# A change to a kernel

A Trainium2 kernel in raw Bass. Each change is traced through the code before it is run; then its result is given, and at the end why.

## The inputs

From the reference program:

~~~python
D_MODEL = 1024
BATCH = 1
SEQ = 256
DEPTH = 2
N_MIXERS = 2
N_META = 16
D_FF = 2816
CONV_WIDTH = 3
HEAD_DIM = 64
V_DIM = 2 * HEAD_DIM
N_HEADS = D_MODEL // (2 * HEAD_DIM)
ROT_DIM = HEAD_DIM // 4
ROPE_THETA = 500000.0
Q_BLOCK = 128
FRONT_PAD = Q_BLOCK - N_META
N_CONV_LAYERS = (DEPTH + N_MIXERS - 1) // N_MIXERS
N_ATTN_LAYERS = DEPTH // N_MIXERS
NORM_EPS = 1e-6
SUBLN_EPS = 1e-5
NEG_INF = -1e30
DEPTH_2 = 1
HEAD_DIM_2 = 128
DSA_HEADS = 4
MOBA_HEADS = 4
IDX_HEADS = 8
IDX_DIM = 64
DSA_TOPK_MAX = 256
MOBA_BLOCK = 256
MOBA_TOPK = 3
D_FF_2 = -(-8 * D_MODEL // 768) * 256
ROPE_THETA_2 = 10000.0
EPS = 1e-6
NEG = -1e30
DSA_Q_BLOCK = 128
MOBA_Q_BLOCK = 32
DSA_W = DSA_HEADS * HEAD_DIM_2
MOBA_W = MOBA_HEADS * HEAD_DIM_2
IN_SIZES = (DSA_W, DSA_W, DSA_W, IDX_HEADS * IDX_DIM, IDX_DIM, IDX_HEADS,
            MOBA_W, MOBA_W, MOBA_W, D_MODEL, D_MODEL)
IN_W = sum(IN_SIZES)
N_MOD = 6
_drawn_inputs = setup_inputs
def setup_inputs(seed=0):
    out = dict(first_inputs(seed))
    for name, value in second_inputs(seed + 1).items():
        if name != "x":
            out[name + "_2"] = value
    return out
def setup_inputs(seed=0):
    import zlib
    import numpy as np
    out = dict(_drawn_inputs(seed))
    spreads = {}
    factors = {'attn_subln_g': 4.648,
     'ln_ffn2': 3.121,
     'b_mod_2': 3.16,
     'g_mix_norm_2': 8.0,
     'g_ffn_norm_2': 6.875,
     'g_q_dsa_2': 8.0,
     'g_k_dsa_2': 8.0,
     'g_q_moba_2': 8.0,
     'g_k_moba_2': 8.0}
    for name, (base, spread) in spreads.items():
        noise = np.random.default_rng([zlib.crc32(name.encode()), seed]).standard_normal(out[name].shape)
        drawn = base * np.exp(spread * noise) if base else spread * noise
        out[name] = __import__('jax').numpy.asarray(drawn.astype(out[name].dtype))
    for name, factor in factors.items():
        out[name] = (out[name] * factor).astype(out[name].dtype)
    return out
~~~

## The kernel

This version passes the check below. Parts that the changes do not touch are left out, as marked.

~~~python
import math
from contextlib import ExitStack
import numpy as np
import concourse.bass as bass
from concourse import mybir
F32, F32R, BF16 = mybir.dt.float32, mybir.dt.float32r, mybir.dt.bfloat16
ACT = mybir.ActivationFunctionType
ALU = mybir.AluOpType
AX = mybir.AxisListType
P = 128
D = 1024
KT = D // P
SEQ, META = 256, 16
TOK = SEQ + META
# ... lines 15 to 18 left out
GROUP = 4
# ... lines 20 to 48 left out
class Stage:
    def __init__(self, plan, name, units, tiles, tokens, k_outer, quad_banks=False, tail=False):
        self.name, self.units, self.tiles, self.T = name, units, tiles, tokens
        self.cols = SEQ + 2 if name == "gate_up" and plan["u"] > N_SHIFTED else tokens
        self.u0, self.t0 = plan["u"], plan["t"]
# ... lines 54 to 66 left out
        for n in range(units):
# ... lines 68 to 80 left out
            if last:
                done += 8 if k_outer else GROUP
# ... lines 83 to 86 left out
    def evicted(self, t):
        return t - self.e_shift
    def tile(self, g):
        if self.name != "w_in":
            return self.t0 + GROUP * g
        return self.t0 + GROUP * (g + 1 if g == 0 else g + 1 - ROW_GROUPS)
    def bank(self, t):
        first = 2 * GROUP if self.name == "w_in" else GROUP
        return (t - self.t0) % 4 if self.quad and t >= self.t0 + first else (t + self.shift) % 8
def build(nc, w_units, mod_units, x_in, vectors, constants, tables2, out):
    ctx = ExitStack()
    with ctx:
# ... lines 99 to 107 left out
        for layer in range(2):
# ... lines 109 to 115 left out
            else:
                stage("qkv", "qkv", 12, 24, TOK, False, True)
# ... lines 118 to 121 left out
        plan["shift"] = GROUP
# ... lines 123 to 131 left out
        for key, n_silu, n_event, n_tiles, x in (
                (("up", 0), 11, 11, FT, 8), ("conv_in", 0, 4, 8, 8), (("up", 1), 11, 11, FT, 8),
                (("up", 2), 11, 11, FT, 8), ("qkv", 0, 4, 8, 8), (("up", 3), 11, 11, FT, 8),
# ... lines 135 to 155 left out
        qk1 = at("qk1", free1 + 4 * TOK * 4, [P, 2, 4, TOK])
# ... lines 157 to 160 left out
        KB = 1024
# ... lines 162 to 168 left out
        gates = at("gates", 32 * KB, [P, 16, SEQ])
# ... lines 170 to 226 left out
        ps = ctx.enter_context(nc.psum_tensor("ps", [P, 8, 512], F32))
# ... lines 228 to 233 left out
        S = {n: sem(n) for n in (
            "hi_ready", "lo_ready", "hi_piece", "lo_piece", "eps_ready", "lam_product", "warm_ready", "warmed", "weights_used", "tile_done", "tile_evicted",
# ... lines 236 to 254 left out
        QK_GROUP, V_GROUP = (0, 2, 3, 5), (1, 4)
        ROW_BANKS = ((0, 1), (2, 3))
# ... lines 257 to 302 left out
        def _(gp):
# ... lines 304 to 307 left out
            for u in range(MOD_UNITS):
# ... lines 309 to 312 left out
                if u == 3 * MOD_PER:
                    gp.wait_ge(S["x_ready"], X0["qkv"] + 1)
# ... lines 315 to 324 left out
        def _(pe):
            c = Count()
            def three_pass(dst, slot, col, hi, lo, start, stop):
                wh, wl = w_hi[:, slot, col:col + P], w_lo[:, slot, col:col + P]
                pe.matmul(dst, wh, hi, start=start, stop=False)
                pe.matmul(dst, wh, lo, start=False, stop=False)
                return pe.matmul(dst, wl, hi, start=False, stop=stop)
            def hi_passes(dst, slot, col, hi):
                pe.matmul(dst, w_hi[:, slot, col:col + P], hi, start=True, stop=False)
                pe.matmul(dst, w_lo[:, slot, col:col + P], hi, start=False, stop=False)
            def wait_bank(st, t, shift=0):
                n = st.evicted(t - (3 if st.quad else 7))
                if t < st.t0 + 8:
                    if st.after_tail:
                        return
                    if st.first_fresh:
                        n = st.evicted(st.t0)
                elif st.name == "w_in" and t < st.t0 + 3 * GROUP:
                    m = t - st.t0 - 2 * GROUP
                    rows_free(ROW_GROUPS - 2 + m // 2, m % 2)
                    return
                pe.wait_ge(S["tile_evicted"], n + shift)
# ... lines 347 to 355 left out
            def group(st, g, xs, i=0, x_base=None, bank_busy=None, between=None, halves=(0, 1)):
                for half in halves:
# ... lines 358 to 361 left out
                    for kk in range(4):
                        k = 4 * half + kk
                        hi_first = x_base is not None and k == 0 and st.u0 > 0
                        if hi_first:
                            pe.wait_ge(S["x_hi_ready"], x_base + 1)
                            for m in range(GROUP):
# ... lines 368 to 378 left out
                        if hi_first:
                            for m in range(GROUP):
# ... lines 381 to 383 left out
                        for m in range(0 if not hi_first else GROUP, GROUP):
# ... lines 385 to 389 left out
                            ins = three_pass(ps[:, st.bank(t), 0:st.cols], u % RING, (kk * GROUP + m) * P,
# ... lines 391 to 398 left out
            def paired(st, g, xs, bank_busy=None, between=None, halves=(0, 1)):
                for half in halves:
                    u = st.u0 + 2 * g + half + (1 if st.name == "w_in" else 0)
                    pe.wait_ge(S["lo_ready"], u + 1)
                    for n in range(8):
                        kk, pair = n % 4, n // 4
                        k = 4 * half + kk
                        for m in (2 * pair, 2 * pair + 1):
# ... lines 407 to 411 left out
                            ins = three_pass(ps[:, st.bank(t), 0:st.cols], u % RING, (kk * GROUP + m) * P,
# ... lines 413 to 515 left out
            def second_group(st, part, jobs=None):
# ... lines 517 to 519 left out
                for n in range(8):
                    k, pair = n % 4, n // 4
                    for m in (2 * pair, 2 * pair + 1):
                        t = st.t0 + GROUP + m
# ... lines 524 to 526 left out
                        ins = three_pass(ps[:, st.bank(t), 0:st.cols], u % RING, (k * GROUP + m) * P,
# ... lines 528 to 535 left out
                        for job in jobs.get(n // 2, ()):
                            job()
                ins.then_inc(S["weights_used"], 1)
                (paired if st.quad else group)(st, 1, (x_hi, x_lo), between=jobs, halves=(1,))
            def first_groups(st, x_base, part=None):
                group_0(st, x_base, part)
                second_group(st, part)
            def gate_up(n, x_base, part=None):
                st = stages["up", n]
                first_groups(st, x_base, part)
                with pe.Fori(0, 4) as i:
                    group(st, 2, (x_hi, x_lo), i)
                    group(st, 3, (x_hi, x_lo), i)
                group(st, 10, (x_hi, x_lo))
            pe.wait_ge(S["warm_ready"], 1)
            for n in range(WARM):
                ins = pe.matmul(ps[:, 0, 0:TOK], ident_b[:, :], mask[:, :], start=True, stop=True)
            ins.then_inc(S["warmed"], 1)
            gate_up(0, 0)
            k_outer(stages["down", 0], (a_hi, a_lo), A0["up", 0])
            conv = stages["conv_in"]
            stats(stages["down", 0], conv)
            first_groups(conv, X0["conv_in"], 0)
            with pe.Fori(0, 2) as i:
                group(conv, 2, (x_hi, x_lo), i)
                group(conv, 3, (x_hi, x_lo), i)
            k_outer(stages["conv_out"], (a_hi, a_lo), A0["conv_in"])
            stats(stages["conv_out"], stages["up", 1])
            gate_up(1, X0["up", 1])
            k_outer(stages["down", 1], (a_hi, a_lo), A0["up", 1])
            stats(stages["down", 1], stages["up", 2])
            gate_up(2, X0["up", 2], 1)
            k_outer(stages["down", 2], (a_hi, a_lo), A0["up", 2])
            qkv = stages["qkv"]
            stats(stages["down", 2], qkv)
            def bank7_free():
                for name, n in (("v_stored", c.now("turned")), ("rotation_read", c.now("rotated")),
                                ("head_std", c.now("head_sums")), ("act_in_ready", I0["qkv"] + c.now("head_spread"))):
                    if n:
                        pe.wait_ge(S[name], n)
            def turn(g, w):
                at_token = (0, META, META + P)[w]
                bank7_free()
                pe.wait_ge(S["tile_evicted"], qkv.evicted(qkv.t0 + GROUP * (V_GROUP[g] + 1)))
                for m in range(4):
                    ins = pe.transpose(ps[:, 7, m * P:(m + 1) * P], v1_T[:, m, at_token:at_token + P], ident)
                ins.then_inc(S["turned"], 1)
                c.up("turned")
            def rot(g, m, bank=7):
                if g == 0 and m == 0:
                    pe.wait_ge(rope1_loaded, 32)
                if bank == 7:
# ... lines 588 to 594 stand in the diff
                g, j, qt = s // 4, s // 2 % 2, s % 2
                n = META + P * (qt + 1)
                pe.wait_ge(S["qk_ready"], 4 * g + 2 + 2 * j)
                if s:
                    pe.wait_ge(S["probs_ready"], 2 * s)
                at_q = META + P * qt
                for comp in range(2):
                    rows = slice(64 * comp, 64 * comp + 64)
                    pe.matmul(ps[:, 4 + comp, 0:n], qk1[rows, g % 2, j, at_q:at_q + P],
                              qk1[rows, g % 2, 2 + j, 0:n], start=True, stop=False)
                for comp in range(2):
                    ins = pe.matmul(ps[:, 4 + comp, n - P:n], ident_b[:, :], mask[:, TOK - P:TOK], start=False, stop=True)
                ins.then_inc(S["scored"], 1)
                c.up("scored")
            def turn_p(s):
                pe.wait_ge(S["weights_ready"], c.up("weights_ready"))
                if s:
                    pe.wait_ge(S["head_sq"], s)
                for w, at_key in enumerate((0, META, META + P)[:s % 2 + 2]):
                    ins = pe.transpose(ps[:, 6, w * P:(w + 1) * P], pair_b[:, 0, at_key:at_key + P], ident)
                ins.then_inc(S["p_turned"], 1)
                c.up("p_turned")
            def values(s):
                pe.wait_ge(S["pT_ready"], s + 1)
                n = s % 2 + 2
                pe.wait_ge(S["v_stored"], 3 * (s // 8) + n)
                for w in range(n):
                    ins = pe.matmul(ps[:, 6, 3 * P:4 * P], v1[:, w, s // 2, :], pT1[:, w, :],
                                    start=w == 0, stop=w == n - 1)
                ins.then_inc(S["pv_done"], 1)
                c.up("pv_done")
            def head_sums(squares, bank, columns=range(8), last=7):
                for n in columns:
                    ins = pe.matmul(ps[:, bank, n:n + 1], squares[:, n // 2, (n % 2) * P:(n % 2) * P + P], ones[:, 0:1],
                                    start=True, stop=True)
                if columns[-1] == last:
                    ins.then_inc(S["head_sums"], 1)
                    c.up("head_sums")
            def head_spread(heads, banks):
                pe.wait_ge(S["head_columns"], c.now("head_sums"))
                for h, bank in zip(heads, (b for b in banks for _ in range(2))):
                    for half in range(2):
                        n = 2 * h + half
                        ins = pe.matmul(ps[:, bank, (n % 4) * P:(n % 4) * P + P],
                                        head_col[:, 8 + n:9 + n].broadcast_to([P, P]), ident, start=True, stop=True)
                ins.then_inc(S["head_spread"], 1)
                c.up("head_spread")
            def subln_sums(half, columns=range(8), last=7):
                bank7_free()
                pe.wait_ge(S["head_sq"], 8 * half + columns[-1] + 1)
                c.n["head_sq"] = 8 * half + columns[-1] + 1
                head_sums(f, 7, columns, last)
# ... lines 647 to 651 left out
            group_0(qkv, X0["qkv"], 2)
            second_group(qkv, 2, {
                1: [lambda: rot(0, 0)], 2: [lambda: rot(0, 2)], 3: [lambda: rot(0, 1)], 4: [lambda: rot(0, 3)],
                7: [lambda: scores(0)]})
            paired(qkv, 2, xs, between={
# ... lines 657 to 662 left out
            paired(qkv, 3, xs, between={
# ... lines 664 to 667 left out
            paired(qkv, 4, xs, between={
# ... lines 669 to 674 left out
            paired(qkv, 5, xs, between={
# ... lines 676 to 687 left out
            def early_slab(k):
                pe.wait_ge(S["tile_evicted"], attn_out.evicted(attn_out.t0))
                slab(attn_out, a_in, A0["qkv"], k // 2, k % 2, early)
            def late_tile(i):
# ... lines 692 to 698 left out
                else:
                    pe.wait_ge(S["act_in_ready"], I0["qkv"] + 4)
# ... lines 701 to 706 left out
            def last_unit():
                u = attn_out.u0 + 3
                pe.wait_ge(S["lo_ready"], u + 1)
                for m in range(8):
                    for k in (6, 7):
                        if m == 0:
                            pe.wait_ge(S["a_ready"], A0["qkv"] + k + 1)
# ... lines 714 to 776 left out
            def key_and_weights():
                pe.wait_ge(S["tile_evicted"], w_in.evicted(w_in.t0 + GROUP))
# ... lines 779 to 788 left out
            def rotate_qi(r):
                pe.wait_ge(S["tile_evicted"], w_in.evicted(w_in.t0 + GROUP * 2))
# ... lines 791 to 803 left out
            def turn_tab(n):
                bank7_free()
                pe.wait_ge(S["tab_scaled"], n + 1)
                for comp in range(2):
                    for qt in range(2):
                        at_col = (2 * comp + qt) * P
                        ins = pe.transpose(ps[:, 7, at_col:at_col + P], gates[:, 2 * n + comp, qt * P:(qt + 1) * P], ident)
# ... lines 811 to 819 left out
            def rows(j, between):
                for half in range(2):
# ... lines 822 to 826 left out
                    for n, (kk, qt) in enumerate(order):
                        k = 4 * half + kk
                        wh, wl = (w[:, u % RING, 4 * P * kk:4 * P * (kk + 1)] for w in (w_hi, w_lo))
                        if k == 0 and j == 0:
                            pe.wait_ge(S["tile_evicted"], w_in.evicted(w_in.t0 + GROUP))
# ... lines 832 to 837 left out
                        dst = ps[:, ROW_BANKS[j % 2][qt], :]
                        xh, xl = (x[:, k, qt * P:(qt + 1) * P] for x in (x_hi, x_lo))
                        pe.matmul(dst, xh, wh, start=k == 0, stop=False)
                        pe.matmul(dst, xl, wh, start=False, stop=False)
                        ins = pe.matmul(dst, xh, wl, start=False, stop=k == KT - 1)
# ... lines 843 to 849 left out
            def first_gates(between):
                u = w_in.u0 + 15
                pe.wait_ge(S["lo_ready"], u + 1)
                for n in range(8):
                    k, pair = n % 4, n // 4
                    for m in (2 * pair, 2 * pair + 1):
# ... lines 856 to 858 left out
                        ins = three_pass(ps[:, w_in.bank(t), 0:SEQ], u % RING, (k * GROUP + m) * P,
# ... lines 860 to 864 left out
            def scores2(s):
                which, pair, qt = s // 4, s // 2 % 2, s % 2
# ... lines 867 to 874 left out
                for comp in range(2):
                    head = 2 * pair + comp
# ... lines 877 to 892 left out
            def values2(s):
                which, pair, n = s // 4, s // 2 % 2, s % 2 + 1
# ... lines 895 to 898 left out
                for comp in range(2):
                    for kt in range(n):
                        ins = pe.matmul(ps[:, 7, comp * P:comp * P + P], v[:, kt, 2 * pair + comp, :],
# ... lines 902 to 939 left out
        def _(dve):
# ... lines 941 to 950 left out
            def split_to(u_end):
                while nxt[0] < min(u_end, n_units):
                    if quarters[0]:
                        low_piece(4 - quarters[0])
                    else:
                        low_part(nxt[0])
                        nxt[0] += 1
# ... lines 958 to 968 left out
            def low_half():
                low_piece(2 if quarters[0] % 2 == 0 else 1)
            def bcast(row, T, n=2):
                return row[:, 0:T].unsqueeze(1).broadcast_to([P, n, T])
            def gated_eviction(n, g, i=0):
                st = stages["up", n]
                T, t, e = st.T, st.t0 + GROUP * g, E0["up", n] + g
# ... lines 976 to 981 left out
                dve.tensor_tensor(gate, ps[:, b:b + 2, 0:C], bcast(rstd, C), ALU.mult).then_inc(S["tile_evicted"], 2)
                dve.wait_ge(S["tile_done"], t + 4 + 8 * i)
                dve.tensor_tensor(up, ps[:, b + 2:b + 4, 0:C], bcast(rstd, C), ALU.mult).then_inc(S["tile_evicted"], 2)
                dve.wait_ge(S["tile_evicted"], st.evicted(t + 4) + 8 * i)
# ... lines 986 to 998 left out
            def gate_up(n):
                st = stages["up", n]
                for g in range(2):
                    split_to(st.u0 + 2 * g + 5)
                    gated_eviction(n, g)
                split_to(st.u0 + 9)
# ... lines 1005 to 1039 left out
            def down(n, mod_work=iter(())):
                st = stages["down", n]
                for n, u in enumerate(range(nxt[0], end_of(st) + 1)):
                    if n in (0, 1, 3, 4, 6, 7):
                        next(mod_work, None)
                    split_to(u + 1)
# ... lines 1046 to 1068 left out
            def tail(st, gain, nx, next_gain, shift=None, normed=True):
                T = st.T
                off = TOK - T
                split_to(nx.u0 + (1 if st is stages["attn_out"] else 2))
# ... lines 1073 to 1090 left out
            def update_and_prepare(T, off, gain, next_gain, shift, normed, nx, update=True, spread=None, src=None, between=None):
# ... lines 1092 to 1096 left out
                for m in range(8 + 2):
# ... lines 1098 to 1107 left out
                    if update and m < 8:
                        if normed:
                            scaled = pair_a[:, m % 2, 0:T]
                            dve.wait_ge(S["vec_chain"], n_v + m + 1)
                        else:
                            scaled = ps[:, src.bank(src.t0 + m), 0:T]
                            dve.wait_ge(S["tile_done"], src.t0 + m + 1)
                        dve.scalar_tensor_tensor(h[:, m, off:off + T], scaled, gain[:, m:m + 1], h[:, m, off:off + T],
# ... lines 1116 to 1148 left out
            def before_evictions(nx, part=None):
                split_to(nx.u0 + 4)
                root(nx.T, between=lambda: split_to(nx.u0 + 5))
# ... lines 1152 to 1157 left out
                split_to(nx.u0 + 5)
# ... lines 1159 to 1198 left out
            split_to(3)
# ... lines 1200 to 1208 left out
            split_to(4)
# ... lines 1210 to 1217 left out
            before_evictions(conv, part=0)
            for g in range(6):
                split_to(conv.u0 + 2 * g + 5)
                t = conv.t0 + GROUP * g
                b = t % 8
                if g < 4:
                    for q, dst in enumerate((pair_a, pair_b)):
                        dve.wait_ge(S["tile_done"], t + 2 + 2 * q)
                        dve.tensor_tensor(dst[:, :, :], ps[:, b + 2 * q:b + 2 * q + 2, 0:TOK], bcast(rstd, TOK),
                                          ALU.mult).then_inc(S["tile_evicted"], 2)
                    dve.wait_ge(S["tile_evicted"], conv.evicted(t + 4))
                    chain(dve.tensor_tensor(pair_a[:, :, :], pair_a[:, :, :], pair_b[:, :, :], ALU.mult))
                    taps = [V_CONV + 8 * j + 2 * g for j in range(3)]
                    for back in range(3):
                        for m in range(2):
                            y, w = f[:, 2 * g + m, back:TOK], vec[:, taps[2 - back] + m:taps[2 - back] + m + 1]
                            if back == 0:
                                ins = dve.tensor_scalar(y, pair_a[:, m, :], w, None, ALU.mult)
                            else:
                                ins = dve.scalar_tensor_tensor(y, pair_a[:, m, 0:TOK - back], w, y, ALU.mult, ALU.add)
                            if m == 0:
                                ins.then_inc(S["vec_chain"], 1)
                                c.up("vec_chain")
                            else:
                                chain(ins)
                else:
                    for q, dst in enumerate((pair_a, pair_b)):
                        k = 4 * (g - 4) + 2 * q
                        e = E0["conv_in"] + 2 * (g - 4) + q
                        dve.wait_ge(S["tile_done"], t + 2 + 2 * q)
                        if g == 5:
                            dve.wait_ge(S["a_ready"], A0["conv_in"] + 2 * q + 2)
                        dve.tensor_tensor(dst[:, :, :], ps[:, b + 2 * q:b + 2 * q + 2, 0:TOK], bcast(rstd, TOK),
                                          ALU.mult).then_inc(S["tile_evicted"], 2)
                        dve.wait_ge(S["tile_evicted"], conv.evicted(t + 2 + 2 * q))
                        dve.tensor_tensor(dst[:, :, :], dst[:, :, :], f[:, k:k + 2, :], ALU.mult)\
                           .then_inc(S["act_in_ready"], 1)
                    for q, src in enumerate((pair_a, pair_b)):
                        k = 4 * (g - 4) + 2 * q
                        dve.wait_ge(S["a_hi_ready"], E0["conv_in"] + 2 * (g - 4) + q + 1)
                        dve.tensor_tensor(a_lo[:, k:k + 2, 0:TOK], src[:, :, :], a_hi[:, k:k + 2, 0:TOK].bitcast(F32),
                                          ALU.subtract).then_inc(S["a_ready"], 2)
            tail(stages["conv_out"], ln(0, 3), stages["up", 1], ln(0, 4))
            before_evictions(stages["up", 1])
            gate_up(1)
            down(1, mod_part(1))
            up2 = stages["up", 2]
            tail(stages["down", 1], g_out[:, 8:16], up2, ln(1, 0))
            before_evictions(up2, part=1)
            gate_up(2)
            down(2, mod_part(2))
# ... lines 1269 to 1277 stand in the diff
                        ins = dve.tensor_tensor(dst[:, m:m + 2, :], ps[:, b:b + 2, 0:T], bcast(rstd, T), ALU.mult)
# ... lines 1279 to 1285 stand in the diff
                col = small[:, s % 4, :]
                dve.wait_ge(S["scored"], s + 1)
                chain(dve.tensor_reduce(col[:, 0:2], ps[:, 4:6, 0:n], AX.X, ALU.max))
                if by is None:
                    ins = dve.tensor_scalar(col[:, 2:4], col[:, 0:2], -scale, None, ALU.mult)
                else:
                    ins = dve.scalar_tensor_tensor(col[:, 2:4], col[:, 0:2], -1.0, by, ALU.mult, ALU.mult)
                ins.then_inc(S["max_ready"], 1)
            def factors():
                s = c.now("weights_ready")
                c.up("weights_ready")
                col = small[:, s % 4, :]
                dve.wait_ge(S["probs_ready"], 2 * s + 2)
                chain(dve.reciprocal(col[:, 6:8], col[:, 4:6]))
                return col
            def peak(s):
                maxima(META + P * (s % 2 + 1), 64 ** -0.5)
            def combine(s):
                n = META + P * (s % 2 + 1)
                col = factors()
                chain(dve.tensor_scalar(pair_a[:, 1, 0:n], pair_a[:, 1, 0:n], col[:, 7:8], lam[:, 5:6], ALU.mult, ALU.mult))
                if s:
                    dve.wait_ge(S["p_turned"], s)
                dve.scalar_tensor_tensor(pair_b[:, 0, 0:n], pair_a[:, 0, 0:n], col[:, 6:7], pair_a[:, 1, 0:n],
                                         ALU.mult, ALU.subtract).then_inc(S["weights_ready"], 1)
                c.up("p_turned")
            def rope(g, m, bank=7):
                x, turned = qk1[:, g % 2, m, :], f[:, 4 + m, :]
                if g == 0 and m == 0:
                    dve.wait_ge(rope1_loaded, 32)
                dve.wait_ge(S["rotated"], c.up("rotated"))
                dve.tensor_tensor(turned, ps[:, bank, 0:TOK], sin1, ALU.mult).then_inc(S["rotation_read"], 1)
                dve.tensor_tensor(x, x, cos1, ALU.mult).then_inc(S["vec_chain"], 1)
                dve.wait_ge(S["rotation_read"], c.up("rotation_read"))
                dve.wait_ge(S["vec_chain"], c.up("vec_chain"))
                dve.tensor_tensor(x, x, turned, ALU.add).then_inc(S["qk_ready"], 1)
            def head_roots(first=0, last=7):
                dve.wait_ge(S["head_std"], c.up("head_std"))
                dve.reciprocal(head_col[:, 8 + first:9 + last], head_col[:, first:last + 1]).then_inc(S["head_columns"], 1)
            def subln(r, bank=7):
                x = o1[:, 2 * r:2 * r + 2, :].rearrange("p a n -> p (a n)")
                dve.wait_ge(S["head_spread"], c.up("head_spread"))
                dve.scalar_tensor_tensor(x, x, g_out[:, 48:49], ps[:, bank, :], ALU.mult, ALU.mult)\
                   .then_inc(S["act_in_ready"], 1)
            def subln_lo(r):
                heads = slice(2 * r, 2 * r + 2)
# ... lines 1332 to 1339 stand in the diff
            low_half()
            rope(0, 2)
            rope(0, 1)
            low_half()
            rope(0, 3)
            low_half()
            evict4(qkv, V_GROUP[0], v1_T[:, :, :], TOK, True)
            peak(0)
            low_half()
            combine(0)
            peak(1)
            low_half()
            combine(1)
# ... lines 1353 to 1362 stand in the diff
            rope(1, 2)
            rope(1, 1)
            rope(1, 3)
# ... lines 1366 to 1374 stand in the diff
            rope(2, 0)
            combine(6)
            low_half()
            peak(7)
            rope(2, 2)
            combine(7)
            rope(2, 1)
            low_half()
            rope(2, 3)
            low_half()
            dve.wait_ge(S["turned"], 3)
            evict4(qkv, V_GROUP[1], v1_T[:, :, :], TOK, True)
            peak(8)
            head_roots()
            low_half()
            combine(8)
            peak(9)
            low_half()
            combine(9)
# ... lines 1394 to 1405 stand in the diff
            peak(12)
            head_roots(0, 3)
            rope(3, 1)
            combine(12)
            low_half()
            peak(13)
            rope(3, 3)
            combine(13)
            peak(14)
            subln(2)
            combine(14)
            subln_lo(2)
            peak(15)
            low_half()
            combine(15)
            low_half()
            head_roots(4, 7)
            subln(3)
            subln_lo(3)
            tail(stages["attn_out"], ln(1, 3), stages["up", 3], ln(1, 4))
            before_evictions(stages["up", 3])
            gate_up(3)
            down(3, mod_part(3))
            w_in = stages["w_in"]
            second_gains(0)
            tail(stages["down", 3], g_out[:, 24:32], w_in, gain2[:, 0:8], shift=mod[:, 0:8])
            def rotation(dst, which, x, r=None):
                cos, sin = tab[:, 2 * which, :], tab[:, 2 * which + 1, :]
                dve.wait_ge(S["rotated"], c.up("rotated"))
                if r is None:
                    swapped = ps[:, 3, 0:SEQ]
                else:
                    x, dst = x[:, 2 * r:2 * r + 2, :], dst[:, 2 * r:2 * r + 2, :]
                    cos, sin = bcast(cos, SEQ), bcast(sin, SEQ)
                    swapped = ps[:, 7, :].rearrange("p (a n) -> p a n", a=2)
                ins = dve.tensor_tensor(dst, swapped, sin, ALU.mult)
                if r is None:
                    for qt in range(2):
                        ins = dve.tensor_scalar(wi[:, qt, :], ps[:, 3, SEQ + qt * P:SEQ + qt * P + 8], IDX_SCALE,
                                                None, ALU.mult)
                ins.then_inc(S["rotation_read"], 1)
                dve.tensor_tensor(x, x, cos, ALU.mult).then_inc(S["vec_chain"], 1)
                dve.wait_ge(S["rotation_read"], c.up("rotation_read"))
                dve.wait_ge(S["vec_chain"], c.up("vec_chain"))
                dve.tensor_tensor(x, x, dst, ALU.add).then_inc(S["roped"], 1)
                c.up("roped")
            def idx_add(r):
                qt, heads = ((0, range(8)), (1, range(4)), (1, range(4, 8)))[r]
                n = P * (qt + 1)
                dve.wait_ge(S["idx_relu"], r + 1)
                src = (work1, work2)[r % 2][:, :, :].rearrange("p a n -> p (a n)")
                for b, i in enumerate(heads):
# ... lines 1458 to 1466 left out
                x = score[:, qt, 0:P * (qt + 1)]
                for _ in range(times):
                    chain(dve.max(top8[:, :], x))
                    chain(dve.match_replace(x, top8[:, :], x, TAKEN))
            def select(qt):
                n = P * (qt + 1)
                x = score[:, qt, 0:n]
                chain(dve.tensor_scalar(x, x, TAKEN / 2, NEG, ALU.is_gt, ALU.mult))
                dve.tensor_tensor(sel[:, qt, 0:n], x, mask[:, META + P - P * qt:META + P - P * qt + n],
                                  ALU.add).then_inc(S["sel_ready"], 1)
            def scale_tables():
                for n in range(4):
                    dve.tensor_scalar(gates[:, 2 * n:2 * n + 2, :], tab[:, 0:2, :], vec[:, V_GQK + ROW_GAIN[n]:V_GQK + ROW_GAIN[n] + 1],
                                      None, ALU.mult).then_inc(S["tab_scaled"], 1)
            def row_roots(n, qt=None):
                first, end = (0, 8) if qt is None else (4 * qt, 4 * qt + 4)
                dve.wait_ge(S["head_std"], c.up("head_std"))
                dst = q_col[:, n // 2, :] if n % 2 == 0 else head_col[:, 8 + first:8 + end]
                dve.reciprocal(dst, head_col[:, first:end]).then_inc(S["head_columns"], 1)
            def row_rope(n, qt):
                if n % 2 == 0:
                    j = ROW_QK[n]
                    src = ps[:, ROW_BANKS[j % 2][qt], :].rearrange("p (a n) -> p a n", a=HEADS2)
                    dve.wait_ge(S["row_sums"], 2 * n + qt + 1)
                else:
                    src = row_k[:, qt, :, :]
                    dve.wait_ge(S["row_scaled"], n - 1 + qt + 1)
                dve.wait_ge(S["tab_stored"], 4)
                if n or qt:
                    dve.wait_ge(S["row_roped"], 2 * n + qt)
                straight, crossed, dst = row_parts[:, 0, :, :], row_parts[:, 1, :, :], row_out[:, qt, :, :]
                cos, sin = (bcast(row_tab[:, n, comp, qt, :], P, HEADS2) for comp in range(2))
                dve.tensor_tensor(straight, src, cos, ALU.mult).then_inc(S["vec_chain"], 1)
                dve.tensor_tensor(crossed, src, sin, ALU.mult).then_inc(S["row_products"], 1)
                dve.wait_ge(S["vec_chain"], c.up("vec_chain"))
                dve.wait_ge(S["row_products"], c.up("row_products"))
                if n:
                    dve.wait_ge(S["rows_turned"], 2 * n - 2 + qt + 1)
                half = P // 2
                dve.tensor_tensor(dst[:, :, 0:half], straight[:, :, 0:half], crossed[:, :, half:P], ALU.subtract)
                dve.tensor_tensor(dst[:, :, half:P], straight[:, :, half:P], crossed[:, :, 0:half], ALU.add)\
                   .then_inc(S["row_roped"], 1)
            def peak2(s):
                first = 4 * (s % 2) + 2 * (s // 2 % 2)
                maxima(P * (s % 2 + 1), None, q_col[:, s // 4, first:first + 2])
            def normalise(s):
                n = P * (s % 2 + 1)
                col = factors()
                dve.wait_ge(S["p_turned"], c.now("p_turned"))
                for comp in range(2):
                    ins = dve.tensor_scalar(pair_b[:, comp, 0:n], pair_a[:, comp, 0:n], col[:, 6 + comp:7 + comp],
# ... lines 1518 to 1525 stand in the diff
            dve.wait_ge(S["tile_done"], w_in.t0 + 4)
            dve.tensor_copy(ki[:, :], ps[:, 0, 0:SEQ])
            dve.tensor_copy(wi_T[:, :], ps[:, 1, 0:SEQ]).then_inc(S["tile_evicted"], 4)
            dve.wait_ge(S["tile_evicted"], w_in.evicted(w_in.t0 + 4))
            split_to(u0 + 5)
            dve.wait_ge(tables_loaded, 16)
            rotation(work1[:, 0, :], 1, ki[:, :])
            scale_tables()
            split_to(u0 + 6)
            store(0, qi)
            rotation(work1, 1, qi, 0)
            low_half()
            rotation(work1, 1, qi, 1)
            low_half()
            idx_add(0)
            low_half()
            low_half()
            idx_add(1)
            low_half()
            low_half()
            idx_add(2)
            take_best(0, TOPK // 8 - 3)
            row_rope(0, 0)
            low_half()
            row_rope(0, 1)
            low_half()
            row_roots(0)
            low_half()
            take_best(0, 3)
            low_half()
            row_roots(1, 0)
            row_rope(1, 0)
            row_roots(1, 1)
            low_half()
            row_rope(1, 1)
            low_half()
            take_best(1, 2)
            low_half()
            low_half()
            peak2(0)
            low_half()
            normalise(0)
            peak2(1)
            low_half()
            normalise(1)
            take_best(1, 1)
            peak2(2)
            low_half()
            normalise(2)
            peak2(3)
            low_half()
            normalise(3)
            row_rope(2, 0)
            low_half()
            row_rope(2, 1)
            low_half()
            row_roots(2)
            low_half()
            row_roots(3, 0)
            take_best(1, 1)
            row_roots(3, 1)
            row_rope(3, 0)
            low_half()
            low_half()
            row_rope(3, 1)
            low_half()
            take_best(1, 1)
            take_best(1, TOPK // 8 - 5)
            for qt in range(2):
                select(qt)
            low_half()
            store(7, gates[:, 0:4, :])
            low_half()
            low_half()
            peak2(4)
            normalise(4)
            peak2(5)
            low_half()
            normalise(5)
# ... lines 1605 to 1621 stand in the diff
            dve.wait_ge(S["gate_ready"], 4)
            for m in range(0, 8, 2):
                t = dsa.t0 + m
                dve.wait_ge(S["tile_done"], t + 2)
                dve.tensor_tensor(gates[:, m:m + 2, :], ps[:, dsa.bank(t):dsa.bank(t) + 2, 0:SEQ], gates[:, m:m + 2, :],
                                  ALU.mult).then_inc(S["tile_evicted"], 2)
            split_to(end_of(moba) + 2)
            for n in range(4 + 2):
                if n < 4:
                    m = 2 * n
                    t = moba.t0 + m
                    dve.wait_ge(S["tile_done"], t + 2)
                    dve.tensor_tensor(gates[:, 8 + m:10 + m, :], ps[:, moba.bank(t):moba.bank(t) + 2, 0:SEQ], gates[:, 8 + m:10 + m, :],
                                      ALU.mult).then_inc(S["tile_evicted"], 2)
                if 1 <= n < 5:
                    m = 2 * (n - 1)
                    dve.wait_ge(S["tile_evicted"], moba.evicted(moba.t0 + m + 2))
                    dve.tensor_tensor(gates[:, m:m + 2, :], gates[:, m:m + 2, :], gates[:, 8 + m:10 + m, :],
                                      ALU.add).then_inc(S["act_in_ready"], 1)
                if n >= 2:
                    m = 2 * (n - 2)
                    dve.wait_ge(S["a_hi_ready"], E0["br"] + n - 2 + 1)
                    dve.tensor_tensor(z_lo[:, m:m + 2, :], gates[:, m:m + 2, :], z_hi[:, m:m + 2, :].bitcast(F32),
                                      ALU.subtract).then_inc(S["a_ready"], 2)
            second_gains(1)
            shift_columns(mod[:, 24:32])
            tail(w_out, mod[:, 16:24], stages["up", 4], gain2[:, 8:16], normed=False)
            before_evictions(stages["up", 4])
            gate_up(4)
            down(4)
            last = stages["down", 4]
            for m in range(8):
                dve.wait_ge(S["tile_done"], last.t0 + m + 1)
                dve.scalar_tensor_tensor(h[:, m, META:TOK], ps[:, last.bank(last.t0 + m), 0:SEQ], mod[:, 40 + m:41 + m],
                                         h[:, m, META:TOK], ALU.mult, ALU.add).then_inc(S["h_ready"], 1)
        @block.scalar
        def _(act):
            c = Count()
            nxt = [0]
            def high_part(u, i=0):
                act.wait_ge(raw_loaded[u % RING], 16 * (u // RING + 1) + 16 * i)
                if u >= RING:
                    name, n = used_by[u - RING]
                    act.wait_ge(S[name], n + (8 if name == "tile_done" else 2) * i)
                act.activation(w_hi[:, u % RING, :], raw[:, u % RING, :], ACT.Copy).then_inc(S["hi_ready"], 1)
            quarters = [0]
            def high_piece():
                u, first = nxt[0], quarters[0]
                if first == 0:
                    act.wait_ge(raw_loaded[u % RING], 16 * (u // RING + 1))
                    act.wait_ge(S[used_by[u - RING][0]], used_by[u - RING][1])
                cols = slice(first * UNIT // 4, (first + 1) * UNIT // 4)
# ... lines 1674 to 1678 left out
            def split_to(u_end):
                while nxt[0] < min(u_end, n_units):
                    high_part(nxt[0])
                    nxt[0] += 1
            def gated(n, g, i=0):
                st = stages["up", n]
                T, t = st.T, st.t0 + GROUP * g
                act.wait_ge(S["tile_evicted"], st.evicted(t + 2) + 8 * i)
# ... lines 1687 to 1695 left out
            def gate_up(n):
                st = stages["up", n]
                for g in range(2):
                    split_to(st.u0 + 2 * g + 5)
                    gated(n, g)
                split_to(st.u0 + 9)
# ... lines 1702 to 1721 left out
            def tail(st, nx, next_gain, full=False, normed=True):
                T = st.T
                off = TOK - T
                split_to(nx.u0 + (1 if st is stages["attn_out"] else 2))
# ... lines 1726 to 1737 left out
            def prepare(T, off, next_gain, full, bank, hi=x_hi, update=True, split_after=None):
                for m in range(8):
# ... lines 1740 to 1745 left out
                    if m == split_after:
                        split_to(1)
# ... lines 1748 to 1753 left out
            def before_evictions(nx, bank):
                split_to(nx.u0 + 5)
# ... lines 1756 to 1788 left out
            split_to(3)
# ... lines 1790 to 1794 left out
            split_to(4)
            root(TOK, side_bank(stages["up", 0]))
            split_to(5)
# ... lines 1798 to 1802 left out
            for g in range(6):
                split_to(conv.u0 + 2 * g + 5)
# ... lines 1805 to 1809 left out
            up1, up2, qkv, up3, w_in = (stages["up", 1], stages["up", 2], stages["qkv"], stages["up", 3], stages["w_in"])
# ... lines 1811 to 1816 left out
            tail(stages["down", 2], qkv, ln(1, 2))
            before_evictions(qkv, side_bank(qkv))
# ... lines 1819 to 1854 left out
            def subln_hi(r):
                heads = slice(2 * r, 2 * r + 2)
                act.wait_ge(S["act_in_ready"], I0["qkv"] + r + 1)
                act.activation(a_hi_s[:, heads, :], o1[:, heads, :], ACT.Copy).then_inc(S["a_hi_ready"], 1)
            def split():
                split_to(nxt[0] + 1)
# ... lines 1861 to 1959 left out
            def store_rows(n, qt):
                dst = qkv2[("q_b", "k_b", "q_a", "k_a")[n]]
                act.wait_ge(S["rows_turned"], 2 * n + qt + 1)
                act.activation(dst[:, :, qt * P:(qt + 1) * P], ps[:, 7, :].rearrange("p (a n) -> p a n", a=HEADS2),
# ... lines 1964 to 1968 left out
            def relu(r):
# ... lines 1970 to 1972 left out
                dst = (work1, work2)[r % 2][:, :, :].rearrange("p (b a) n -> p b (a n)", b=2)
                act.activation(dst, ps[:, 4:6, :], ACT.Relu).then_inc(S["idx_relu"], 1)
# ... lines 1975 to 1998 left out
            split_to(w_in.u0 + 6)
# ... lines 2000 to 2082 left out
            for k in range(4):
                act.wait_ge(S["tile_evicted"], w_in.evicted(w_in.t0 + GROUP * (k + 3)))
                act.activation(gates[:, 4 * k:4 * k + 4, :], gates[:, 4 * k:4 * k + 4, :], ACT.Sigmoid)\
                   .then_inc(S["gate_ready"], 1)
            dsa, moba = stages["br_dsa"], stages["br_moba"]
            split_to(end_of(dsa) + 3)
            split_to(end_of(moba) + 3)
            for m in range(0, 8, 2):
                act.wait_ge(S["act_in_ready"], I0["br"] + m // 2 + 1)
                act.activation(z_hi[:, m:m + 2, :], gates[:, m:m + 2, :], ACT.Copy).then_inc(S["a_hi_ready"], 1)
# ... lines 2093 to 2099 left out
            split_to(n_units)
# ... lines 2101 to 2133 left out
def _layout(a):
# ... lines 2135 to 2137 left out
    def pairs(w, starts):
# ... lines 2139 to 2141 left out
    def gate_up(w):
        return grouped(pairs(w, [s for g in range(FT // 2) for s in (256 * g, FF + 256 * g)]))
    units = []
    for i in range(2):
        units += [gate_up(a["ffn1_w_gu"][i]), k_outer(a["ffn1_w_down"][i])]
        if i == 0:
            w = a["conv_w_in"][0]
            units += [grouped(np.concatenate([pairs(w, [s for g in range(4) for s in (D + 256 * g, 2 * D + 256 * g)]),
                                              w[:, 0:D]], axis=1)),
                      k_outer(a["conv_w_out"][0])]
        else:
            w = a["attn_w_qkv"][0]
            v = 2 * D
            units += [grouped(pairs(w, [0, D, v, v + 256, 256, D + 256, 512, D + 512, v + 512, v + 768, 768, D + 768])),
# ... lines 2156 to 2193 left out
~~~

## The check

Each version is built for the chip and then run in the instruction-level simulator with its race detector on. The run must end, and the outputs must be finite and agree with the reference within bounds. A version can fail by a data race, a semaphore race, a deadlock, NaN or inf, wrong values, a read of memory that it has not written, or a refusal by the build. The simulator fills memory that was never written with NaN and refuses most reads of bytes that still belong to an earlier tile. The race detector takes semaphore waits and drains, with what follows from them, as order. Queue order serves between TensorE's matmuls and transposes, except in the row-tile case below; on another engine it does not order a compute instruction's write after an earlier compute instruction's read, whatever the distance. It also counts as data races, when nothing orders them, two engines on one PSUM bank and 32-partition quadrant, reads included; two matmuls from different row tiles of one tiling mode into one bank and quadrant; and two Pool instructions in which different Q7 cores both read or both write the same 16 partitions, the cores being counted from each operand's start partition. A wait on an engine's compute instruction covers its earlier compute instructions. Most reads of SBUF or PSUM bytes last written under another tensor's name are refused, padding included.

## Change 1, to the kernel above

~~~diff
--- before.py
+++ after.py
@@ -588,7 +588,7 @@
                     bank7_free()
                 else:
                     pe.wait_ge(S["probs_ready"], 2 * c.now("scored"))
-                pe.wait_ge(S["tile_evicted"], qkv.evicted(qkv.t0 + GROUP * (QK_GROUP[g] + 1)))
+                pe.wait_ge(S["tile_evicted"], qkv.evicted(qkv.t0 + GROUP * QK_GROUP[g] + (2 if m < 2 else 4)))
                 pe.matmul(ps[:, bank, 0:TOK], rot1, qk1[:, g % 2, m, :], start=True, stop=True).then_inc(S["rotated"], 1)
                 c.up("rotated")
             def scores(s):
@@ -1269,9 +1269,9 @@
             qkv = stages["qkv"]
             tail(stages["down", 2], g_out[:, 16:24], qkv, ln(1, 2))
             before_evictions(qkv, part=2)
-            def evict4(st, g, dst, T, scaled):
+            def evict4(st, g, dst, T, scaled, pairs=(0, 1)):
                 t = st.tile(g)
-                for m in (0, 2):
+                for m in (2 * pair for pair in pairs):
                     b = st.bank(t + m)
                     dve.wait_ge(S["tile_done"], t + m + 2)
                     if scaled:
@@ -1279,7 +1279,7 @@
                     else:
                         ins = dve.tensor_copy(dst[:, m:m + 2, :], ps[:, b:b + 2, 0:T])
                     ins.then_inc(S["tile_evicted"], 2)
-                dve.wait_ge(S["tile_evicted"], st.evicted(t + 4))
+                dve.wait_ge(S["tile_evicted"], st.evicted(t + 2 * pairs[-1] + 2))
             def maxima(n, scale, by=None):
                 s = c.now("scored")
                 c.up("scored")
@@ -1332,8 +1332,8 @@
                 dve.wait_ge(S["a_hi_ready"], E0["qkv"] + r + 1)
                 dve.tensor_tensor(a_lo_s[:, heads, :], o1[:, heads, :], a_hi_s[:, heads, :].bitcast(F32),
                                   ALU.subtract).then_inc(S["a_ready"], 2)
-            def evict_qk(g):
-                evict4(qkv, QK_GROUP[g], qk1[:, g % 2, :, :], TOK, True)
+            def evict_qk(g, pairs=(0, 1)):
+                evict4(qkv, QK_GROUP[g], qk1[:, g % 2, :, :], TOK, True, pairs)
             evict_qk(0)
             low_half()
             rope(0, 0)
@@ -1353,10 +1353,11 @@
             peak(2)
             combine(2)
             peak(3)
-            low_half()
+            evict_qk(1, (0,))
             combine(3)
             low_half()
-            evict_qk(1)
+            evict_qk(1, (1,))
+            low_half()
             low_half()
             rope(1, 0)
             low_half()
@@ -1366,9 +1367,10 @@
             peak(4)
             low_half()
             combine(4)
+            evict_qk(2, (0,))
             peak(5)
             low_half()
-            evict_qk(2)
+            evict_qk(2, (1,))
             combine(5)
             low_half()
             peak(6)
@@ -1394,12 +1396,13 @@
             peak(10)
             combine(10)
             subln(0)
+            evict_qk(3, (0,))
             peak(11)
             low_half()
             subln(1)
             combine(11)
             subln_lo(0)
-            evict_qk(3)
+            evict_qk(3, (1,))
             rope(3, 0)
             rope(3, 2, bank=4)
             subln_lo(1)
@@ -1518,8 +1521,8 @@
                                             None, ALU.mult)
                 ins.then_inc(S["weights_ready"], 1)
                 c.up("p_turned")
-            def store(g, dst):
-                evict4(w_in, g, dst[:, :, :], SEQ, False)
+            def store(g, dst, pairs=(0, 1)):
+                evict4(w_in, g, dst[:, :, :], SEQ, False, pairs)
             u0 = w_in.u0
             split_to(u0 + 4)
             mod_evict(3, 2)
@@ -1605,17 +1608,21 @@
             peak2(6)
             low_half()
             normalise(6)
+            store(8, gates[:, 4:8, :], (0,))
             peak2(7)
-            store(8, gates[:, 4:8, :])
+            store(8, gates[:, 4:8, :], (1,))
             normalise(7)
+            split_to(u0 + 23)
+            store(9, gates[:, 8:12, :], (0,))
             split_to(u0 + 24)
-            store(9, gates[:, 8:12, :])
-            split_to(u0 + 26)
+            store(9, gates[:, 8:12, :], (1,))
+            split_to(u0 + 25)
             for which in range(2):
                 heads = slice(4 * which, 4 * which + 4)
                 dve.wait_ge(S["a_hi_ready"], E0["w_in"] + which + 1)
                 dve.tensor_tensor(o2_lo[:, heads, :], f[:, heads, 0:SEQ], o2_hi[:, heads, :].bitcast(F32),
                                   ALU.subtract).then_inc(S["a_ready"], 4)
+            split_to(u0 + 26)
             store(10, gates[:, 12:16, :])
             dsa, moba, w_out = stages["br_dsa"], stages["br_moba"], stages["w_out"]
             split_to(end_of(dsa) + 3)
~~~

### Trace

1. Hunks in order.
 - `rot`: the wait on `tile_evicted` becomes `GROUP * QK_GROUP[g] + (2 if m < 2 else 4)`. It guards the PE read of `qk1[:, g % 2, m, :]`.
 - `evict4`: gains `pairs`; the loop runs over chosen pairs, and the closing wait becomes `t + 2 * pairs[-1] + 2`.
 - `evict_qk`: passes `pairs` on.
 - Group 1: pair 0 goes before `combine(3)`, pair 1 after; one `low_half()` moves behind them.
 - Group 2: pair 0 goes before `peak(5)`.
 - Group 3: pair 0 goes before `peak(11)`.
 - `store`: takes `pairs`. `store(8)` pair 0 goes before `peak2(7)`; `store(9)` is split around unit splits; `split_to(u0 + 26)` moves behind the `o2_lo` loop.

2. `rot` count. Pair 0 of a group is tiles t, t+1, written to `dst[:, 0:2, :]`; pair 1 writes `dst[:, 2:4, :]`. For g=1, QK_GROUP is 2, so m=0 and 1 wait for evicted(t0+10), and m=2 and 3 for evicted(t0+12). DVE evicts in the order 0, V 1, 2, 3, V 4, 5, pair by pair, each `.then_inc(S["tile_evicted"], 2)`. The count t0+10 therefore means slices 0 and 1 are written. While PE reads slice 0, DVE writes slices 2 and 3: disjoint bytes.

3. `evict4` closing wait. With (0,) it is t+2, with (1,) t+4, with (0, 1) t+4, equal to the old value. `rope` later reads `x` on DVE after pair 1's wait, and the Trainium skill names such a semaphore wait among what removes a stale same-engine read after a write on VectorE. For w_in, `st.tile(g)` is unchanged. `tile_done` is awaited at t+m+2 as before, so no increments change in order or size.

4. Overwrites in `qk1`. Group 2 goes into buffer 0, last read by scores 0 to 3. Before the moved `evict_qk(2, (0,))`, DVE has passed `peak(4)`, which waited `scored` ≥ 5. DVE's own earlier `rope(0, m)` accesses are ordered too, through `qk_ready`, PE's scores, and `scored`. Group 3 goes into buffer 1, read by scores 4 to 7; `peak(10)` has waited `scored` ≥ 11. Group 1 in buffer 1 has no earlier QK user in the printed lines. No overwrite race here.

5. PSUM banks. qkv groups from 2 on use `(t - self.t0) % 4`, so pair 0 sits in banks 0, 1 and pair 1 in banks 2, 3. For quad stages `wait_bank` waits `st.evicted(t - 3)`: group 3, m=0 needs tiles through t-4, which pair 0 of group 2 supplies. Banks 4, 5 (scores), 6 and 7 are untouched by the eviction. PE refilling banks 0, 1 while DVE reads 2, 3 is different banks, so no collision.

6. Could a low half taken away starve PE? Pair 0 of group 2 ends in unit +5 (u0 + 2·2 + 1). `before_evictions` ends at `split_to(nx.u0 + 5)`, units +0 to +4. Five `low_half()` calls precede the new `evict_qk(1, (0,))`: after `evict_qk(0)`, `rope(0, 1)`, `rope(0, 3)`, `peak(0)`, `peak(1)`. Those are two and a half units, so +5 and +6 are ready.
 For group 3, unit +7 is needed; by the new place ten calls have run, covering through +9. For group 5, unit +11 is needed; seventeen calls cover through +12. Low parts need the high parts first, so ACT has supplied those units too, and a later blocked ACT softmax cannot withhold them.

7. Same count in w_in. Group 8 uses units u0+17 and u0+18. `split_to(u0 + 6)` and then 29 `low_half()` calls before the new `store(8, ..., (0,))` give units through u0+19. Group 9 uses u0+19 and u0+20; `split_to(u0 + 23)` covers them. Group 10 uses u0+21 and u0+22, also covered by that. Moving `split_to(u0 + 26)` behind `o2_lo` withholds only unit u0+25, beyond w_in; the loop waits for `a_hi_ready`, which `store(10)` already stood behind.

8. Could DVE wait for a tile that PE finishes only after a job needing DVE's next step? In `paired`, pair 0 ends at n=3 of the second half.
 - Group 1: `evict_qk(1, (0,))` now stands before `combine(3)`. A `turn_p(3)` placed in group 2 before that point would wait for `weights_ready` 4 and close a cycle. The `between` of group 2 is left out.
 - Group 2: pair 0 stands before `peak(5)`, so `scores(6)`, needing `probs_ready` 12, must not come earlier than group 3's pair 0. `turn_p(5)` was already behind the whole group, since `evict_qk(2)` stood before `combine(5)`.
 - Group 3: pair 0 stands before `peak(11)`, so `turn_p(11)` must follow pair 0 of group 5. `scores(12)` needs `qk_ready` 14, hence this eviction anyway. `subln(1)` also moves behind pair 0, so a reuse of bank 7 through `bank7_free` before that point is to be weighed as well.
 These job tables are not printed, so no cycle is shown.

9. w_in variant of that question. `peak2(7)` is the last softmax, so no further scores follow. The turn for s=7 needs `normalise(7)`, which already stood behind all of `store(8)`. ACT's softmax 7 is later, but group 8's high parts exist by step 7. No cycle appears in these lines.

10. `gates[:, 4:6, :]` is written before `peak2(7)`. These slices held scaled tables, read by `turn_tab`; DVE waited `tab_stored` ≥ 4 in `row_rope` long before, which follows those turns. `peak2(7)` itself touches `small`, `q_col` and banks 4, 5 only. The sigmoid waits for whole groups, `GROUP * (k + 3)`, so it cannot start on half a store.

11. Counters. `c.now("weights_ready")`, `scored` and `p_turned` move only in `peak`, `combine`, `normalise`, whose mutual order is unchanged. The semaphore increments by DVE on `tile_evicted` stay from one engine and in tile order, and `low_half` totals match: one removed, one added. Operands are the same two-tile slices as before, so legality is unaltered.

12. Weighing. Data order, banks, counts and unit supply close on printed lines. The riskiest new access is PE's `rot` reading slices 0 and 1 after half a group; the pairwise `.then_inc(S["tile_evicted"], 2)` closes it. The remaining risk is a deadlock through the unprinted job tables, most of all `turn_p(3)` or `turn_p(11)` ahead of pair 0. Nothing printed shows it, so the forecast is a pass.

Verdict before the run: it passes the check (chance of passing: 80 in 100).

### Result

The version failed with a data race.

~~~text
PsumBankConflict: PSUM bank conflict (core 0): PE WRITE(ps) and the earlier DVE READ(ps) both use PSUM bank 7, partitions 0-31, and nothing orders them: the earlier instruction is DVE instruction #674 and engine PE is only synchronized with DVE instructions through #673.
Prior Instruction I-11303 : DVE TensorTensor out=[dt.float32@qk1_56_set+544:[[2176, 128], [1, 544]]] in=[dt.float32@ps_set+3072:[[4096, 128], [512, 2], [1, 272]], dt.float32@rstd_87_set:[[272, 128], [0, 2], [1, 272]]] op=AluOpType.mult  update:S[tile_evicted]+=2
Current Instruction I-4701 :  PE Matmult wait:S[tile_evicted]>=158 out=[dt.float32@ps_set+3584:[[4096, 128], [1, 272]]] in=[dt.float32@qk1_56_set:[[2176, 128], [1, 272]], dt.float32@tab1_60_set:[[672, 128], [1, 128]]] start_tensor_calc=True stop_tensor_calc=True tile_size=(128, 128) tile_position=(0, 0)  update:S[rotated]++1
~~~

## Trying a fix

PE's matmul is `rot(0, 0)`: it reads `qk1` at slice 0, writes offset 3584 = 7 · 512, bank 7, and waits `tile_evicted` >= 158. DVE instruction #674 is pair 1 of `evict_qk(0)`: output at `qk1` +544, slices 2 and 3, input from 3072, banks 6 and 7. Tiles before `t0 + 8` take `(t + self.shift) % 8`, so group 0's last tile occupies bank 7; step 5 considered only groups from 2 on. The old count, `t0 + 4`, also protected that bank. The new `2 if m < 2 else 4` makes it `t0 + 2`, covering only #673, pair 0. A repair that leaves the rotation in bank 7 must order group 0's pair 1 before it. Restoring its count at this wait suffices; later QK groups sit in banks 0 to 3, while rotations use 7 or 4.

~~~diff
--- before.py
+++ after.py
@@ -589,5 +589,5 @@
                 else:
                     pe.wait_ge(S["probs_ready"], 2 * c.now("scored"))
-                pe.wait_ge(S["tile_evicted"], qkv.evicted(qkv.t0 + GROUP * QK_GROUP[g] + (2 if m < 2 else 4)))
+                pe.wait_ge(S["tile_evicted"], qkv.evicted(qkv.t0 + GROUP * QK_GROUP[g] + (2 if g and m < 2 else 4)))
                 pe.matmul(ps[:, bank, 0:TOK], rot1, qk1[:, g % 2, m, :], start=True, stop=True).then_inc(S["rotated"], 1)
                 c.up("rotated")
~~~

For g = 0 the wait is again the passing version's `t0 + 4`, so DVE's read of bank 7 ends before PE writes it. `evict_qk(0)` finishes before `rope(0, 0)` waits for `rotated`, so the wait adds no cycle. Groups 2, 3 and 5 keep the half-group count, and every split eviction stays. The main risk is a deadlock through the left-out job tables around `combine(3)`, `peak(5)` or `peak(11)`, which the first fault could have hidden. Chance of passing: 86 in 100.

The patched version passed the check.

The run confirms the cure, though not on a chip. It gives up only the overlap of `rot(0, 0)` with the eviction of group 0's second pair; every split eviction stays. No run tested the other hunks alone. One number of the try is false: "Tiles before `t0 + 8`". For qkv the branch is `first = 2 * GROUP if self.name == "w_in" else GROUP`, so the modulo 4 starts at `t0 + 4`.

## Why change 1 failed

The deciding rule, one PSUM bank and quadrant used by two engines, comes from the check. The Trainium skill's PSUM page says it also holds on trn2: status 1004 and wrong data when accesses overlap. A rotation written first would also destroy the unread fourth tile (not run). Before the change, only the whole-group wait protected bank 7; `bank7_free()` does not cover evictions.

The trace in hindsight. Step 5 failed: "Banks 4, 5 (scores), 6 and 7 are untouched by the eviction." It looked only at "groups from 2 on" and never placed group 0.

The printed code gives the place. The stages before qkv hold 3 × 44 tiles of gate_up, 4 × 8 of k_outer and 24 of conv_in, so t0 is 188, and 188 % 8 = 4. `plan["shift"] = GROUP` stands after the qkv stage, and conv evicts with `b = t % 8`, which points to a shift of zero. Group 0 then fills banks 4 to 7.

Step 2 compared only the `qk1` bytes that `rot` reads, and left out its output in bank 7. Step 1 had already named only that read as what the wait guards. Step 12 repeated the omission, and its "Data order, banks, counts and unit supply close on printed lines" is false as to the banks. Step 6 also miscounts, on the safe side: it leaves out the `low_half()` after `rope(0, 0)`, so six, eleven and eighteen calls precede the three moved evictions, not five, ten and seventeen. The cycles left open in step 8 do not arise: the patched version keeps every moved eviction and passes.

To carry over. When the count of a wait is lowered, list everything the old count ordered before the waiting instruction, the last use of the bytes and of the PSUM bank that it writes included, and work out the banks for the first group separately when the bank formula has a first-group branch.
